# A change to a kernel

A Trainium2 kernel in raw Bass. Each change is traced through the code before it is run; then its result is given, and at the end why.

## The inputs

From the reference program:

~~~python
D_MODEL = 1024
BATCH = 1
SEQ = 256
DEPTH = 2
N_MIXERS = 2
N_SELF_HEADS = 12
N_MEM_HEADS = 4
HEAD_DIM = 64
SELF_WIDTH = N_SELF_HEADS * HEAD_DIM
MEM_WIDTH = N_MEM_HEADS * HEAD_DIM
MIX_WIDTH = SELF_WIDTH + MEM_WIDTH
N_MEM = 256
D_FF = -(-8 * D_MODEL // (3 * 256)) * 256
FOX_Q_BLOCK = 128
MOBA_BLOCK = 256
MOBA_TOPK = 3
MOBA_Q_CHUNK = 32
N_FOX_LAYERS = (DEPTH + 1) // 2
N_MOBA_LAYERS = DEPTH // 2
FOX_PROJ = 3 * SELF_WIDTH + N_SELF_HEADS + MEM_WIDTH
MOBA_PROJ = 3 * SELF_WIDTH + MEM_WIDTH
NEG = -1e30
RMS_EPS = 1e-6
DEPTH_2 = 1
CHUNK = 64
Q_BLOCK = 128
EPS = 1e-6
MLA_HEADS = 8
QK_NOPE = 64
QK_ROPE = 32
QK_HEAD = QK_NOPE + QK_ROPE
V_HEAD = 64
Q_LORA = 256
KV_LORA = 128
ROPE_THETA = 10000.0
LRU_WIDTH = 1024
LRU_BLOCKS = 8
LRU_BW = LRU_WIDTH // LRU_BLOCKS
CONV_WIDTH = 4
LRU_C = 8.0
PEER_HEADS = 8
N_KEYS = 128
N_EXPERTS = N_KEYS * N_KEYS
PEER_DKEY = 256
PEER_HALF = PEER_DKEY // 2
PEER_TOPK = 16
TOKEN_BLOCK = 128
_drawn_inputs = setup_inputs
def setup_inputs(seed=0):
    out = dict(first_inputs(seed))
    for name, value in second_inputs(seed + 1).items():
        if name != "x":
            out[name + "_2"] = value
    return out
def setup_inputs(seed=0):
    import zlib
    import numpy as np
    out = dict(_drawn_inputs(seed))
    spreads = {}
    factors = {'norm_mix': 3.374,
     'norm_mem': 8.0,
     'b_ada_2': 2.693,
     'norm1_g_2': 8.0,
     'q_a_norm_g_2': 8.0,
     'kv_a_norm_g_2': 8.0,
     'q_norm_g_2': 8.0,
     'k_norm_g_2': 8.0,
     'conv_b_2': 5.206,
     'b_rg_2': 30.474,
     'b_ig_2': 21.498,
     'norm2_g_2': 44.634}
    for name, (base, spread) in spreads.items():
        noise = np.random.default_rng([zlib.crc32(name.encode()), seed]).standard_normal(out[name].shape)
        drawn = base * np.exp(spread * noise) if base else spread * noise
        out[name] = __import__('jax').numpy.asarray(drawn.astype(out[name].dtype))
    for name, factor in factors.items():
        out[name] = (out[name] * factor).astype(out[name].dtype)
    return out
~~~

## The kernel

This version passes the check below. Parts that the changes do not touch are left out, as marked.

~~~python
from contextlib import ExitStack
import numpy as np
import concourse.bass as bass
from concourse import mybir
P = 128
T = 256
NB = T // P
D = 1024
KC = D // P
FF = 2816
NF = FF // P
HEADS = 12
ITEMS = 32
DH = 64
QKH = 96
NOPE, ROPE = 64, 32
MH = 8
LAG = 3
RING = 6
ADA_SLOTS = 3
ADA_FF0 = ADA_SLOTS * (NF - 4) // 2
SPLITS = 3
DMAU = 2
# ... lines 24 to 29 stand in the diff
EPS = 1e-6
LRU_C = 8.0
F32 = mybir.dt.float32
F32R = mybir.dt.float32r
U32 = mybir.dt.uint32
I32 = mybir.dt.int32
ALU = mybir.AluOpType
ACT = mybir.ActivationFunctionType
AXX = mybir.AxisListType.X
LAYER_TILES = [21, 20]
PAIRS = 4
FUSED = (("qm", 0, 0), ("qm", 1, 1), ("q", 0, 1), ("k", 0, 1), ("v", 0, 1), ("v", 1, 0),
         ("q", 1, 1), ("k", 1, 1), ("q", 2, 1), ("k", 2, 1), ("v", 2, 0), ("v", 3, 0),
         ("q", 3, 1), ("k", 3, 1), ("q", 4, 1), ("k", 4, 1), ("v", 4, 0), ("v", 5, 0),
         ("q", 5, 1), ("k", 5, 1), ("wo", 0, 1), ("wo", 1, 1)) + tuple(("wo", c, 0) for c in range(2, KC))
FREE_STEPS = (5, 10, 11, 17)
PAIR_ORDER = (6, 7, 0, 1, 2, 3, 4, 5)
HELD = 3
EARLY = 6
FQ_BANK = 1
NORM_BANK = 3
ROPE_BANK = 6
WARM = 6
STARTING = 13
PROJ_UNITS = [33, 32]
LAYER_AT = [0, PROJ_UNITS[0] + 3 * NF]
FUSED_AT = [LAYER_AT[0] + 5, LAYER_AT[1] + 4]
def stream_order():
    order = []
    for layer in range(2):
        at, gate = LAYER_AT[layer], 1 - layer
        first = {"q": at + 4 + gate, "k": at + 10 + gate, "v": at + 16 + gate, "qm": at + 22 + gate, "wo": at + 24 + gate}
        order += list(range(at, at + 4 + gate))
        order += [first[kind] + c for kind, c, _ in FUSED]
        order += list(range(at + PROJ_UNITS[layer], at + PROJ_UNITS[layer] + 3 * NF))
    order += list(range(LAT_AT, WA_AT))
    order += [WA_AT + 3 * pair for pair in range(4)]
    order += [WA_AT + 3 * pair + 1 + o for pair in range(4) for o in range(2)]
    order += list(range(WO2_AT, N_UNITS))
    return order
def tile_banks(layer):
    names = [("km", 0), ("km", 1), ("vm", 1)] + [("gate", 0)] * (1 - layer)
    names += [(kind, c) for kind, c, _ in FUSED if kind != "v" or c % 2]
    return {name: a % 4 for a, name in enumerate(names)}
def second_banks():
    names = [("lat", 0), ("lat", 1), ("lat", 2)] + [("lx", c) for c in range(KC)]
    names += [("uq", a) for a in range(4)] + [("ukv", a) for a in range(4)]
    names += [("gate", c) for c in range(KC)] + [("lru", c) for c in range(KC)]
    for c in range(16):
        names.append(("merge", c))
        if c < 4:
            names += [("qk", 2 * c), ("qk", 2 * c + 1)]
    names += [(kind, c) for kind in ("wa", "wl", "wo") for c in range(KC)]
    return {name: a % 4 for a, name in enumerate(names)}
def group_steps():
    steps, at = [], 0
    for _, _, k in FUSED:
        steps.append(at if k else None)
        at += k
    return steps
QUERY_AT = (2, 6)
EARLY_ROWS = 4
SCORES_AT = 8
NATURAL_AT = (2, 4, 6, 8)
GATE_AT = (10, 12)
LAT_AT = sum(LAYER_TILES) + 2 * PAIRS + 2 * (KC + 3 * NF)
LX_AT = LAT_AT + 3
GATE2_AT = LX_AT + KC
MERGE_AT = GATE2_AT + KC
WA_AT = MERGE_AT + 16
WL_AT = WA_AT + 4
WO2_AT = WL_AT + KC
SPLIT_UNITS = WO2_AT + KC
N_UNITS = SPLIT_UNITS + 16
SIDE = 10
N_UNITS += N_UNITS % DMAU
GROUP_FROM = 4
LATE_GROUPS = 5
LX_TAKEN = sum(LAYER_TILES) + 3
LATENT_TAKEN = LX_TAKEN + KC + 1 + 8
RGIG_TAKEN = LATENT_TAKEN + KC + KC
QUERIES_FROM = RGIG_TAKEN + 16 + 4
SCORES_FROM = QUERIES_FROM + 3
FINAL_TAKEN = SCORES_FROM + 8 * 3 + 4 + 2
COLS = {}
_at = 0
for _name, _n in (("norm_mix0", 8), ("norm_mix1", 8), ("norm_mem0", 8), ("norm_mem1", 8), ("norm_ffn0", 8),
                  ("norm_ffn1", 8), ("norm_final", 8), ("norm1", 8), ("norm2", 8), ("q_a", 2), ("kv_a", 1),
                  ("conv_w", 32), ("conv_b", 8), ("b_rg", 8), ("b_ig", 8), ("lam", 8), ("b_ada", 48),
                  ("b_f", 1)):
    COLS[_name] = _at
    _at += _n
N_COLS = _at
CONST = {}
_at = 0
for _name, _n in (("ident", P), ("ones", T), ("causal", T), ("chunked", T), ("dist", T),
                  ("pick", HEADS * P), ("iota", 16), ("freq", 16)):
    CONST[_name] = _at
# ... lines 128 to 134 stand in the diff
        def beneath(name, shape):
            with nc.sbuf_tensor(name, shape, F32R) as t:
                return [t[:, a] for a in range(shape[1])]
        def sem(name):
            return ctx.enter_context(nc.semaphore(name))
        ring = sb("ring", [P, RING * D])
        X = sb("X", [P, KC, T])
        X2L, = beneath("x2_lo", [P, 1, KC, T])
        XN = sb("XN", [P, KC, T])
        rope_split, = beneath("rope_split", [P, 1, 2, KC, ROPE])
        WKRH, WKRL = rope_split[:, 0], rope_split[:, 1]
        WKR = rope_split
        MEM = sb("MEM", [P, KC, T])
        RECH, = beneath("rec_hi", [P, 1, KC, T])
        SQ = sb("SQ", [P, KC, T])
        attn_split, = beneath("attn_split", [P, 1, 4, KC, T])
        YL, YH = attn_split[:, 2], attn_split[:, 3]
        wide_splits = attn_split[:, 0].rearrange("p c t -> p (c t)")
        MEML, MEMH = beneath("mem_split", [P, 2, KC, T])
        xg_split, = beneath("xg_split", [P, 1, 4 * KC * T])
        XGH = xg_split[:, 4096:4096 + KC * (T + 2)].rearrange("p (c t) -> p c t", c=KC)
        XGL = attn_split[:, 0]
        attn = sb("attn", [P, 4 * KC * T])
        QT = attn[:, 0:2048].rearrange("p (c t) -> p c t", c=KC)
        KT = attn[:, 4096:6144].rearrange("p (c t) -> p c t", c=KC)
        V = attn[:, 6144:8192].rearrange("p (b e) -> p b e", b=NB)
        HT = attn[:, 2048:4096].rearrange("p (c t) -> p c t", c=KC)
        HH = MEMH
        early_splits = beneath("early_splits", [P, 2, 2 * D])
        late_f32r, = beneath("late_f32r", [P, 1, 4, KC, T])
        RECL = late_f32r[:, 3]
        late = sb("late", [P, 8192])
        LG = late[:, 4096:6144].rearrange("p (c t) -> p c t", c=KC)
        MN = late[:, 6144:8192].rearrange("p (c t) -> p c t", c=KC)
        XC = MN
        XH, XL = beneath("x_split", [P, 2, KC, T])
        mid = sb("mid", [P, 8 * 259 + 4 * 768])
        LX = mid[:, 0:8 * 259].rearrange("p (c t) -> p c t", c=KC)
        QKN = mid[:, 8 * 259:8 * 259 + 4 * 768].rearrange("p (s e) -> p s e", s=4)
        TH = mid[:, 0:KC * T].rearrange("p (c t) -> p c t", c=KC)
        X2H, = beneath("x2_hi", [P, 1, KC, T])
        ada = sb("ada", [P, 2 * D])
        ada_parts = [ada[:, 0:D], ada[:, D:2 * D], late[:, 5120:6144]]
        FH, FL = beneath("product_split", [P, 2, 2, T])
        soft = sb("soft", [P, 12 * T])
        SC = soft[:, 4 * T:8 * T].rearrange("p (s t) -> p s t", s=4)
        PR = soft[:, 8 * T:12 * T].rearrange("p (s t) -> p s t", s=4)
        PT = soft[:, 0:4 * T].rearrange("p (s t) -> p s t", s=4)
        SG = SC[:, 0:2, :]
        GS = SC[:, 2:4, :]
        US = PR[:, 2:4, :]
        FXH, FXL = attn_split[:, 2], attn_split[:, 3]
        start_units = soft[:, 0:P]
        XU = soft[:, 0:KC * 2 * (P + 1)].rearrange("p (c b t) -> p c b t", c=KC, b=NB)
        FA = PR
        late_split, = beneath("late_split", [P, 1, 2 * D])
        latw = sb("latw", [P, 2 * MH * QKH + MH * 128])
        splits = early_splits
        con = sb("con", [P, N_CONST])
        col = sb("col", [P, N_COLS])
        gains = sb("gains", [P, 2, QKH])
        cs = late[:, 4096:5120]
        pos_i = sb("pos_i", [P, NB], I32)
        wkr = sb("wkr", [P, KC, ROPE])
        wuq = latw[:, 0:2 * MH * QKH].rearrange("p (k e) -> p k e", k=2)
        wukv = latw[:, 2 * MH * QKH:]
        HL, = beneath("heads_lo", [P, 1, KC, T])
        wrg = sb("wrg", [P, KC, P])
        wig = sb("wig", [P, KC, P])
        key_split, = beneath("key_split", [P, 1, 2 * D])
        subk = sb("subk", [P, 16, NKEYS])
        RS = sb("RS", [P, T])
        RM = sb("RM", [P, T])
        mod = sb("mod", [P, 48])
        adat = sb("adat", [P, ADA_SLOTS])
        spare = sb("spare", [P, 1])
        blank = sb("blank", [P, P])
        gs1 = sb("gs1", [P, 8])
        gs2 = sb("gs2", [P, 8])
        nmax = sb("nmax", [P, 8])
        ssum = sb("ssum", [P, 8])
        rsum = sb("rsum", [P, 8])
        FY, FG, FT, FQ = (mid[:, a * T:(a + 1) * T] for a in range(16, 20))
        MG = [latw[:, c * T:(c + 1) * T] for c in range(10)]
        MG += [w[:, 2 * c:2 * c + 2, :].rearrange("p c t -> p (c t)") for w in (wrg, wig) for c in range(4)][:6]
        Y = attn[:, 4096:6144].rearrange("p (c t) -> p c t", c=KC)
        DG = soft[:, 0:2 * T]
        two_sums = sb("two_sums", [P, KC, 2])
        roots = sb("roots", [P, 6, NB])
        gsf = sb("gsf", [P, 8])
        lat_shift = sb("lat_shift", [P, 6])
        query_shift = sb("query_shift", [P, 6])
        KR = sb("KR", [P, NB, 2, ROPE])
        ang = sb("ang", [P, 8, 32])
        hs8 = sb("hs8", [P, 4, 16])
        spl = sb("spl", [P, 5, 8])
        QQ = [(ada if j < 8 else latw)[:, (j % 8) * T:(j % 8 + 1) * T] for j in range(16)]
        S = mid[:, 0:4096]
        side = [attn[:, 2048 + a * D:2048 + (a + 1) * D] for a in range(2)]
        side += [late[:, 4096 + a * D:4096 + (a + 1) * D] for a in range(4)]
        side += [mid[:, 2048 + a * D:2048 + (a + 1) * D] for a in range(2)]
        side += [MEM[:, 4 * a:4 * a + 4, :].rearrange("p c t -> p (c t)") for a in range(2)]
        XNAT = ring[:, 0:2048].rearrange("p (b d) -> p b d", b=NB)
# ... lines 238 to 243 stand in the diff
        TK2, CAND, CAND2 = (tk[:, a * T:(a + 1) * T] for a in range(1, 4))
        small = tk[:, 1024:1536]
        EQ = soft[:, KC * 2 * (P + 1):KC * 2 * (P + 1) + 2 * T]
        PROD = tk[:, 1536:2048]
        pk_i = sb("pk_i", [P, 112], U32)
        idx = sb("idx", [P, 3, EXPK], U32)
        dot = sb("dot", [P, 2, EXPK])
        gel = sb("gel", [P, 8])
        wts = sb("wts", [P, 8])
        gexp = sb("gexp", [P, 2, 20])
        prob = sb("prob", [P, 2, EXPK])
        best2 = sb("best2", [P, 2, EXPK])
        ident = con[:, CONST["ident"]:CONST["ident"] + P]
        ones = con[:, CONST["ones"]:CONST["ones"] + T]
        causal = con[:, CONST["causal"]:CONST["causal"] + T]
        chunked = con[:, CONST["chunked"]:CONST["chunked"] + T]
        dist = con[:, CONST["dist"]:CONST["dist"] + T]
        iota16 = con[:, CONST["iota"]:CONST["iota"] + 16]
        freq = con[:, CONST["freq"]:CONST["freq"] + 16]
        def colv(name, c=0):
            return col[:, COLS[name] + c:COLS[name] + c + 1]
        PS = ctx.enter_context(nc.psum_tensor("PS", [P, 8, 512], F32))
        H2N = [PS[:, 4 + 2 * b:6 + 2 * b, :].rearrange("p a e -> p (a e)") for b in range(NB)]
        unit_landed = [sem(f"unit_landed{s}") for s in range(RING)]
        units_begun = sem("units_begun")
        hi_ready = sem("hi_ready")
        split_begun = sem("split_begun")
        mh_ready, ml_ready = sem("mh_ready"), sem("ml_ready")
        xh_ready, xl_ready = sem("xh_ready"), sem("xl_ready")
        fh_ready, fl_ready = sem("fh_ready"), sem("fl_ready")
        latent_loaded = sem("latent_loaded")
        blank_set, units_set = sem("blank_set"), sem("units_set")
        mem_landed = sem("mem_landed")
        cols_loaded, x_loaded, setup_loaded = sem("cols_loaded"), sem("x_loaded"), sem("setup_loaded")
        const_loaded = sem("const_loaded")
        ada_landed = [sem(f"ada_landed{s}") for s in range(ADA_SLOTS)]
        ada_used = sem("ada_used")
        x_updated = sem("x_updated")
        tile_for = {"act": sem("tile_for_act"), "vec": sem("tile_for_vec"), "res": sem("tile_for_residual"),
                    "std": sem("sum_for_std")}
        took = {"act": sem("act_took"), "vec": sem("vec_took"), "res": x_updated, "std": sem("std_ready")}
        residual_squared, summed = sem("residual_squared"), sem("summed")
        squared, normed, mem_normed = sem("squared"), sem("normed"), sem("mem_normed")
        vec_step, act_step = sem("vec_step"), sem("act_step")
        fgate_logs, fcum_ready = sem("fgate_logs"), sem("fcum_ready")
        scores_ready, masked, rowmax = sem("scores_ready"), sem("masked"), sem("rowmax")
        exp_done, p_ready, pt_ready, pt_copied = sem("exp_done"), sem("p_ready"), sem("pt_ready"), sem("pt_copied")
        pv_done, heads_ready, heads_lo = sem("pv_done"), sem("heads_ready"), sem("heads_lo")
        down_part = sem("down_part")
        sums_set, pair_sums, root, mean_ready, diag_set, spread, rs_copied = (
            sem("sums_set"), sem("pair_sums"), sem("root"), sem("mean_ready"), sem("diag_set"), sem("spread"), sem("rs_copied"))
        rope_hi, rope_lo = sem("rope_hi"), sem("rope_lo")
        rech_ready, recl_ready, yh_ready, yl_ready = sem("rech_ready"), sem("recl_ready"), sem("yh_ready"), sem("yl_ready")
        keys_loaded, scaled = sem("keys_loaded"), sem("scaled")
        gained, shift_set = sem("gained"), sem("shift_set")
        query_made, query_scaled = sem("query_made"), sem("query_scaled")
        krope_set, qk_squared = sem("krope_set"), sem("qk_squared")
        gate_scaled, up_scaled = sem("gate_scaled"), sem("up_scaled")
        gate_ready, up_ready, silu_done, ff_ready, down_done = (
            sem("gate_ready"), sem("up_ready"), sem("silu_done"), sem("ff_ready"), sem("down_done"))
        c_ready, angle_ready, trig_ready = sem("c_ready"), sem("angle_ready"), sem("trig_ready")
        lora_normed = sem("lora_normed")
        gsf_set, shift2_set = sem("gsf_set"), sem("shift2_set")
        odd_squared = sem("odd_squared")
        lat_made, lat_scaled = sem("lat_made"), sem("lat_scaled")
        hsq_ready, hstd_ready, qk_normed = sem("hsq_ready"), sem("hstd_ready"), sem("qk_normed")
        lam_ready, sp_exp, sp_ln, sp_ready = sem("lam_ready"), sem("sp_exp"), sem("sp_ln"), sem("sp_ready")
        conv_ready, decay_ready, one_m_ready, root_ready, rec_ready = (
            sem("conv_ready"), sem("decay_ready"), sem("one_m_ready"), sem("root_ready"), sem("rec_ready"))
        y_ready, g2diag = sem("y_ready"), sem("g2diag")
        idx_ready, best_ready, gexp_ready, prob_ready, dot_ready, gelu_ready, w_ready = (
            sem("idx_ready"), sem("best_ready"), sem("gexp_ready"), sem("prob_ready"), sem("dot_ready"), sem("gelu_ready"),
# ... lines 316 to 321 stand in the diff
        half_summed = sem("half_summed")
        result_ready, stored = sem("result_ready"), sem("stored")
        def counts():
            awaited, made = {}, {}
            def due(s, k=1):
                awaited[s.name] = awaited.get(s.name, 0) + k
                return awaited[s.name]
            def one(s, k=1):
                made[s.name] = made.get(s.name, 0) + k
                return 1
            def own(s):
                return made[s.name]
            return due, one, own
        def fills_wait(u):
            return u in [at + len(FUSED) - KC + HELD for at in FUSED_AT]
        def split_of(u):
            if fills_wait(u):
                return wide_splits
            if u % SPLITS < 2:
                return splits[u % SPLITS]
            return late_split if u < LAT_AT else key_split if u < WA_AT else wide_splits
        def raw(u):
            return ring[:, (u % RING) * D:(u % RING + 1) * D]
        def hi_of(u):
            return split_of(u)[:, 0:D]
        def lo_of(u):
            return split_of(u)[:, D:2 * D]
        groups = [[(pair, b) for pair in PAIR_ORDER for b in range(NB)]] * 2
        groups.append([(pair, b) for pair in range(4) for b in range(NB)])
        group_base = [0, 16, 32]
        MEM_GROUPS = 4
        mask_base = [-MEM_GROUPS, 12 - MEM_GROUPS, 24]
        group_at = group_steps()
        banks = [tile_banks(0), tile_banks(1), second_banks()]
        def ff_bank(layer, which, par):
            return (1 - layer + 2 * which + par) % 4
        def early_bank(j, b):
            return 2 + j % 2 - 2 * b
        def masks_by(layer, g):
            return mask_base[layer] + g + 1
        def low_heads(layer, pair):
            return HL[:, pair, :] if layer < 2 else MEMH[:, 4 + pair, :]
        def keys_of(pair, b):
            return T if pair >= 6 else P * (b + 1)
        def two(t, g, nk):
            return t[:, 2 * (g % 2):2 * (g % 2) + 2, 0:nk]
        def score_banks(nk):
            return PS[:, 4:6, 0:nk]
        def halves(bank, nk):
            return PS[:, bank, :].rearrange("p (s t) -> p s t", s=2)[:, :, 0:nk]
        block = ctx.enter_context(nc.Block())
        @block.sync
        def _(sp):
            order = stream_order()
            def unit_rows(a, i=None):
                if i is None:
                    return wstream[a // DMAU][:, (a % DMAU) * D:(a % DMAU + 1) * D]
                return wstream[bass.ds(i * (RING // DMAU) + a // DMAU, 1)].rearrange("o p e -> (o p) e")[
                    :, (a % DMAU) * D:(a % DMAU + 1) * D]
            def load(u, a, i=None):
                sp.dma_start(ring[:, (u % RING) * D:(u % RING + 1) * D], unit_rows(a, i)).then_inc(unit_landed[u % RING], 16)
            for layer in range(2):
                at = LAYER_AT[layer]
                for u in range(at, at + PROJ_UNITS[layer]):
                    if u == 0:
                        sp.wait_ge(mem_landed, 16)
                    if u == 2:
                        sp.wait_ge(x_loaded, 16)
                    if u == RING:
                        sp.dma_start(con[:], const).then_inc(const_loaded, 16)
                    if u >= RING:
                        sp.wait_ge(units_begun, u - RING + 1)
                    load(u, order[u])
                at += PROJ_UNITS[layer]
                with sp.Fori(0, 3 * NF // RING) as i:
                    for m in range(RING):
                        sp.wait_ge(units_begun, i * RING + (at + m - RING + 1))
                        load(at + m, at + m, i)
            def load_side(pair):
                for j in range(2 * pair, 2 * pair + 2):
                    sp.dma_start(side[j], unit_rows(order[SPLIT_UNITS + j])).then_inc(query_landed[pair], 16)
            for u in range(LAT_AT, SPLIT_UNITS + 16 - SIDE):
                if u == WL_AT + RING:
                    sp.wait_ge(rec_ready, KC)
                    load_side(3)
                    load_side(4)
                    load_side(1)
                if u == WO2_AT + RING:
                    sp.wait_ge(split_begun, WL_AT + 1)
                    load_side(0)
                if u == SPLIT_UNITS + RING - 1:
                    sp.wait_ge(split_begun, WO2_AT + 1)
                    load_side(2)
                sp.wait_ge(units_begun, u - RING + 1)
                load(u, order[u + SIDE] if u >= SPLIT_UNITS else order[u])
            sp.wait_ge(result_ready, 1)
            sp.dma_start(out[0], XNAT[:, 0, :]).then_inc(stored, 16)
            for g in range(2):
                sp.wait_ge(result_ready, g + 2)
                sp.dma_start(out[1][:, g * 512:(g + 1) * 512], XNAT[:, 1, g * 512:(g + 1) * 512]).then_inc(stored, 16)
            sp.wait_ge(stored, 16 * 3)
        @block.gpsimd
        def _(gp):
# ... lines 425 to 446 stand in the diff
                if i in freed_by_query:
                    gp.wait_ge(query_made, freed_by_query[i])
                if i >= SLOTS:
                    gp.wait_ge(row_used, i - SLOTS + 1)
                gp.indirect_dma_start(UV[i % SLOTS], None, expert_uv,
                                      bass.IndirectOffsetOnAxis(ap=idx[:, n % 3, k:k + 1], axis=0)
                                      ).then_inc(row_landed[i % SLOTS], 16)
            for i in range(ROWS):
                row(i)
        @block.tensor
        def _(pe):
            due, one, own = counts()
            free = {}
            made = {"act": 0, "vec": 0, "res": 0, "std": 0}
            unit = [0]
            def begin(bank):
                if bank in free:
                    pe.wait_ge(*free[bank])
            def handed(bank, by):
                made[by] += 1
                free[bank] = (took[by], made[by])
                return 1
            def slot_of(u):
                pe.wait_ge(unit_landed[u % RING], 16 * (u // RING + 1))
                return lambda k: ring[:, (u % RING) * D + k * P:(u % RING) * D + (k + 1) * P]
            def next_unit():
                unit[0] += 1
                return slot_of(unit[0] - 1)
            def tile_T(bank, by, src, waits=None):
                begin(bank)
                w = next_unit()
                for k in range(KC):
                    if waits is not None:
                        pe.wait_ge(waits, due(waits))
                    mm = pe.matmul(PS[:, bank, 0:T], w(k), src[:, k, :], start=(k == 0), stop=(k == KC - 1))
                    if k == 0:
                        mm.then_inc(units_begun, 1)
                mm.then_inc(tile_for[by], handed(bank, by))
            def split_T(out, u, i, xh, xl, hi_waits=None, lo_waits=None):
                pe.wait_ge(hi_ready, u + 1 if i is None else i * RING + (u + 1))
                for k in range(KC):
                    if hi_waits is not None:
                        pe.wait_ge(hi_waits, due(hi_waits))
                    mm = pe.matmul(out, hi_of(u)[:, k * P:(k + 1) * P], xh[:, k, :], start=(k == 0), stop=False)
                    if k == 0:
                        mm.then_inc(split_begun, 1)
                pe.wait_ge(units_begun, u + 1 if i is None else i * RING + (u + 1))
                for k in range(KC):
                    pe.matmul(out, lo_of(u)[:, k * P:(k + 1) * P], xh[:, k, :], start=False, stop=False)
                for k in range(KC):
                    if lo_waits is not None:
                        pe.wait_ge(lo_waits, due(lo_waits))
                    mm = pe.matmul(out, hi_of(u)[:, k * P:(k + 1) * P], xl[:, k, :], start=False, stop=(k == KC - 1))
                return mm
            def proj(bank, u, x, waits=(None, None)):
                begin(bank)
                mm = split_T(PS[:, bank, 0:T], u, None, x[0], x[1], *waits)
                mm.then_inc(tile_for["act"], handed(bank, "act"))
            def pair_half(bank, u, half, x):
                if half == 0:
                    begin(bank)
                xh, xl = x
                pe.wait_ge(hi_ready, u + 1)
                pe.wait_ge(units_begun, u + 1)
                for b in range(NB):
                    for q in range(4):
                        k = 4 * half + q
                        whi, wlo = (w[:, q * T:(q + 1) * T] for w in (hi_of(u), lo_of(u)))
                        for x, w in ((xh, whi), (xh, wlo), (xl, whi)):
                            first = b == 0 and q == 0 and w is whi and x is xh
                            mm = pe.matmul(PS[:, bank, b * T:(b + 1) * T], x[:, k, b * P:(b + 1) * P], w,
                                           start=first and half == 0, stop=(k == KC - 1 and x is xl), skip_group_check=True)
                            if first:
                                mm.then_inc(split_begun, 1)
                if half:
                    mm.then_inc(tile_for["act"], handed(bank, "act"))
# ... lines 523 to 542 left out
            def group_scores(layer, g):
# ... lines 544 to 555 left out
                rows = [slice(DH * hh, DH * hh + DH) if layer < 2 else slice(0, QKH) for hh in range(2)]
                for hh, r in enumerate(rows):
# ... lines 558 to 562 left out
                for hh, r in enumerate(rows):
# ... lines 564 to 598 left out
            def out_part(bank, u, chunks, first=False, last=False, signal=False):
                pe.wait_ge(hi_ready, u + 1)
                for w, heads in ((hi_of(u), HH), (lo_of(u), HH), (hi_of(u), HL)):
                    if first is False:
                        pe.wait_ge(units_begun, u + 1)
                    for k in chunks:
                        mm = pe.matmul(PS[:, bank, 0:T], w[:, k * P:(k + 1) * P], heads[:, k, :],
                                       start=first, stop=last and heads is HL and k == chunks[-1], skip_group_check=True)
                        if signal:
                            mm.then_inc(split_begun, 1)
                        first = signal = False
                return mm
            pair_taken = {}
            def first_block(layer):
# ... lines 613 to 656 left out
                for c in range(HELD):
# ... lines 658 to 661 left out
                    out_part(bank["wo", c], u, PAIR_ORDER[:EARLY], first=True, signal=c == 0)
# ... lines 663 to 670 left out
                out_part(bank["wo", HELD], out_at + HELD, PAIR_ORDER[:EARLY], first=True)
# ... lines 672 to 675 left out
                for c in range(HELD + 1, KC):
                    u = out_at + c
                    begin(bank["wo", c])
                    mm = out_part(bank["wo", c], u, PAIR_ORDER, first=True, last=True, signal=True)
                    mm.then_inc(tile_for["res"], handed(bank["wo", c], "res"))
            def feed_forward(layer):
# ... lines 682 to 697 left out
                def down(f, par, u, i, first=False, last=False):
# ... lines 699 to 702 left out
                    for o in range(KC):
                        out_o = PS[:, 4 + o // 2, (o % 2) * T:(o % 2 + 1) * T]
                        whi, wlo = (w[:, o * P:(o + 1) * P] for w in (hi_of(u), lo_of(u)))
                        mm = pe.matmul(out_o, whi, FH[:, par, :], start=first and o % 2 == 0, stop=False,
# ... lines 707 to 719 left out
                down(0, 0, u + 4, None, first=True)
# ... lines 721 to 725 left out
                with pe.Fori(0, (NF - 4) // 2) as i:
# ... lines 727 to 888 left out
            def key_scores(h, bank, blocks=range(NB)):
                begin(bank)
                for b in blocks:
                    for q in range(2):
                        j = 2 * h + q
                        mm = pe.matmul(PS[:, bank, b * T + q * NKEYS:b * T + (q + 1) * NKEYS],
# ... lines 895 to 968 left out
            def weigh_rows(first, last):
                with pe.Fori(0, (last - first) // SLOTS) as turn:
                    for m in range(SLOTS):
                        pe.wait_ge(row_landed[m], turn * 16 + 16 * (first // SLOTS + 1))
                        pe.wait_ge(diag_ready, turn * SLOTS + (first + m + 1))
                        for g in range(2):
                            mm = pe.matmul(PS[:, 2 * (first // (8 * EXPK)) + g, :], DIAG[:, m, :],
# ... lines 976 to 1008 left out
        def _(act):
# ... lines 1010 to 1138 left out
            def feed_forward(layer):
# ... lines 1140 to 1171 left out
                with act.Fori(0, (NF - 4) // 2) as i:
# ... lines 1173 to 1179 left out
                for f in (NF - 2, NF - 1):
                    silu(f, f % 2)
                    split_hi(u)
                    if layer == 0:
                        half = KC // 2 * (f % 2)
                        chunks_hi(MEMH, MN, mem_normed, mh_ready, range(half, half + KC // 2))
# ... lines 1186 to 1353 left out
            for j in range(2):
                shift_query(j, slice(0, P), j + 1)
            take(S[:, 0:T], PS[:, 6, 0:T])
            exp_best(0)
            for j in range(2):
                shift_query(j, slice(P, T), j + 3)
# ... lines 1360 to 1362 left out
            for j in range(2, 4):
                shift_query(j, slice(0, T), j + 3)
# ... lines 1365 to 1367 left out
            shift_query(4, slice(0, T), 7)
            for i in range(1, EARLY_ROWS):
                weight(i)
            shift_query(5, slice(0, T), 8)
# ... lines 1372 to 1391 left out
        def _(ve):
# ... lines 1393 to 1542 left out
            def ada_sum(landings, step, j, s):
                w = ada_parts[s]
                ve.wait_ge(ada_landed[s], landings)
# ... lines 1546 to 1548 left out
                ve.tensor_copy(mod[:, bass.ds(j, 1)], adat[:, s:s + 1]).then_inc(ada_used, 1)
            def modulation():
                ve.wait_ge(ada_used, 48)
# ... lines 1552 to 1558 left out
            def feed_forward(layer):
# ... lines 1560 to 1609 left out
                if layer == 0:
                    with ve.Fori(0, loops) as i:
# ... lines 1612 to 1616 left out
                    one(vec_step, ADA_FF0)
                else:
                    with ve.Fori(0, (48 - ADA_FF0) // ADA_SLOTS) as i:
                        for m in range(2):
                            looped(u, i, m)
                            for a in ((0, 1) if m == 0 else (2,)):
                                ada_sum(i * 16 + 16 * (ADA_FF0 // ADA_SLOTS + 1), i * 3 + (steps + a + 1),
                                        i * 3 + (ADA_FF0 + a), a)
                            split_lo(u + 3 * m + 2, i)
                    one(vec_step, 48 - ADA_FF0)
# ... lines 1627 to 1630 left out
                    with ve.Fori((48 - ADA_FF0) // ADA_SLOTS, loops) as i:
# ... lines 1632 to 1637 left out
                for f in (NF - 2, NF - 1):
# ... lines 1639 to 1644 left out
                    if layer == 0:
                        half = KC // 2 * (f % 2)
                        chunks_lo(MEML, MN, MEMH, mh_ready, ml_ready, range(half, half + KC // 2))
# ... lines 1648 to 1668 left out
            def trig(b, q):
# ... lines 1670 to 1672 left out
                shift = float(np.float32(np.pi / 2)) if q else 0.0
                ve.tensor_scalar(ang[:, b, q * 16:q * 16 + 16], freq, hs8[:, 0, b:b + 1], None, ALU.mult).then_inc(vec_step, one(vec_step))
                ve.wait_ge(vec_step, own(vec_step))
                ve.tensor_scalar(ang[:, 6 + b, q * 16:q * 16 + 16], ang[:, b, q * 16:q * 16 + 16],
                                      float(np.float32(1 / (2 * np.pi))), 0.25 * q, ALU.mult, ALU.add).then_inc(vec_step, one(vec_step))
# ... lines 1678 to 1683 left out
                turns = ang[:, 6 + b, q * 16:q * 16 + 16]
                two_pi = 2 * np.pi
                p1 = 6.28125
                p2 = float(np.float32(round((two_pi - p1) * 2 ** 21) / 2 ** 21))
                p3 = float(np.float32(two_pi - p1 - p2))
                for part in (p1, p2, p3):
                    dst = ang[:, 2 + b, q * 16:q * 16 + 16]
                    ve.scalar_tensor_tensor(dst, turns, -part, src, ALU.mult, ALU.add).then_inc(vec_step, one(vec_step))
# ... lines 1692 to 1696 left out
                last = ve.tensor_scalar(dst, dst, float(np.nextafter(np.float32(np.pi), np.float32(0))),
                                        -float(np.nextafter(np.float32(np.pi), np.float32(0))), ALU.min, ALU.max)
# ... lines 1699 to 1857 left out
            for c in range(16):
# ... lines 1859 to 1875 left out
                if 1 <= c <= 4:
                    q = slice(2 * (c - 1), 2 * c)
# ... lines 1878 to 1882 left out
                if 4 <= c < 4 + 4:
                    q = slice(2 * (c - 4), 2 * (c - 4) + 2)
# ... lines 1885 to 1930 left out
            def scale_query(b):
                cols = slice(b * P, (b + 1) * P)
# ... lines 1933 to 1949 left out
            def top_part(n, q):
# ... lines 1951 to 1955 left out
                src = [S[:, at + p * NKEYS:at + (p + 1) * NKEYS] for p in range(2)]
                src2 = [TK2[:, p * NKEYS:(p + 1) * NKEYS] for p in range(2)]
# ... lines 1958 to 1996 left out
                else:
                    decode(n, q - 10, slice(0, EXPK))
            def decode(n, q, ks):
# ... lines 2000 to 2019 left out
                elif q == 4:
# ... lines 2021 to 2024 left out
                    ve.scalar_tensor_tensor(small[:, 128:144][:, ks], small[:, 96:112][:, ks], float(NKEYS),
# ... lines 2026 to 2028 left out
            def first_tops():
# ... lines 2030 to 2034 left out
                for q in range(6):
                    decode(0, q, slice(0, 8))
# ... lines 2037 to 2055 left out
            def gated_sum(b, half=slice(0, 2)):
                cols = slice(half.start * 512, half.stop * 512)
                tmp = soft[:, 0:4 * T][:, cols]
                ve.tensor_tensor(tmp, PS[:, 2 * b + half.start:2 * b + half.stop, :].rearrange("p a e -> p (a e)"), G2[:, cols],
# ... lines 2060 to 2068 left out
            for n in range(GROUPS):
# ... lines 2070 to 2073 left out
                for k in range(EXPK):
                    row_dot(n * EXPK + k)
                    if n == 0 and k == 0:
                        for q in range(6):
                            decode(0, q, slice(8, EXPK))
# ... lines 2079 to 2104 left out
            gated_sum(1, slice(0, 1))
            ve.wait_ge(row_used, ROWS)
            gated_sum(1, slice(1, 2))
# ... lines 2108 to 2115 left out
def _spread(v, width):
    full = np.zeros(v.shape[:-1] + (P,), v.dtype)
    full[..., 0:width] = v
    full[..., DH:DH + width] = v
    return full
def _stream(n):
    units = []
    sw = HEADS * DH
    for layer in range(2):
        if layer == 0:
            w = n["w_in_fox"][0]
            gate, wqm = w[:, 3 * sw:3 * sw + HEADS], w[:, 3 * sw + HEADS:]
        else:
            w = n["w_in_moba"][0]
            wqm = w[:, 3 * sw:]
        kv = n["w_mem_kv"][layer]
        units += [_tiles(kv[:, 0:T]), _pairs(kv[:, T:])]
        if layer == 0:
            units.append(_tiles(_spread(gate, HEADS)))
        units += [_tiles(w[:, 0:2 * sw]), _pairs(w[:, 2 * sw:3 * sw]), _tiles(wqm), _tiles(n["w_out"][layer])]
        gate, up = _tiles(n["w_gate_up"][layer][:, :FF]), _tiles(n["w_gate_up"][layer][:, FF:])
        down = n["w_down"][layer].reshape(NF, P, D)
        ff = [gate[0], up[0]]
        for f in range(1, NF):
            ff += [gate[f], up[f], down[f - 1]]
        units.append(np.stack(ff + [down[NF - 1]]))
    w = n["w_in_2"][0]
    units += [_tiles(w[:, 0:384]), _tiles(w[:, 416:416 + 4 * D])]
    wa = n["w_o_attn_2"][0].reshape(4, P, 4, 2, P).transpose(2, 1, 3, 0, 4).reshape(4, P, D)
    wl = _tiles(n["w_o_lru_2"][0])
    for pair in range(4):
        units += [wa[pair:pair + 1], wl[2 * pair:2 * pair + 2]]
    units += [_tiles(n["w_out_2"][0]), _tiles(n["w_query_2"][0])]
    units = np.concatenate(units)
    pad = N_UNITS - units.shape[0]
    if pad:
        units = np.concatenate([units, np.zeros((pad, P, D), units.dtype)])
    return np.ascontiguousarray(units.reshape(N_UNITS // DMAU, DMAU, P, D).transpose(0, 2, 1, 3).reshape(
        N_UNITS // DMAU, P, DMAU * D))
def _constants():
    c = np.zeros((P, N_CONST), np.float32)
    q = np.arange(P)[:, None] + P
    k = np.arange(T)[None, :]
    c[:, CONST["ident"]:CONST["ident"] + P] = np.eye(P)
    c[:, CONST["ones"]:CONST["ones"] + T] = 1.0
    c[:, CONST["causal"]:CONST["causal"] + T] = np.where(k <= q, 0.0, NEG)
    c[:, CONST["chunked"]:CONST["chunked"] + T] = np.where(k // 64 <= q // 64, 0.0, NEG)
    c[:, CONST["dist"]:CONST["dist"] + T] = np.where(k <= q, k - q, NEG)
    for h in range(HEADS):
        for r in (h, DH + h):
            c[r, CONST["pick"] + h * P:CONST["pick"] + (h + 1) * P] = -1.0
    c[:, CONST["iota"]:CONST["iota"] + 16] = np.arange(16)
    power = np.power(np.float32(10000.0), np.arange(0, ROPE, 2, dtype=np.float32) / np.float32(ROPE))
    c[:, CONST["freq"]:CONST["freq"] + 16] = np.float32(1.0) / power.astype(np.float32)
    return c
def kernel(**inputs):
    import concourse.bacc as bacc
    from concourse.bass_utils import run_bass_kernel_spmd
    n = {k: np.asarray(v) for k, v in inputs.items()}
    w_in = n["w_in_2"][0]
    vectors = [n["norm_mix"][0], n["norm_mix"][1], n["norm_mem"][0], n["norm_mem"][1], n["norm_ffn"][0],
               n["norm_ffn"][1], n["norm_final"], n["norm1_g_2"][0], n["norm2_g_2"][0], n["q_a_norm_g_2"][0],
               n["kv_a_norm_g_2"][0], n["conv_w_2"][0].reshape(-1), n["conv_b_2"][0], n["b_rg_2"][0],
               n["b_ig_2"][0], n["lru_lambda_2"][0], n["b_ada_2"][0], _spread(n["b_fgate"][0], HEADS)]
    arrays = {
        "wstream": _stream(n),
        "x_t": n["x"][0].T.reshape(KC, P, T).transpose(1, 0, 2),
        "mem_t": n["mem"][0].T.reshape(KC, P, T).transpose(1, 0, 2),
        "cols": np.concatenate([_columns(v) for v in vectors], axis=1),
        "const": _constants(),
        "head_gains": np.broadcast_to(np.stack([n["q_norm_g_2"][0], n["k_norm_g_2"][0]]), (P, 2, QKH)),
        "c_rows": np.broadcast_to(n["c_2"], (P, D)),
        "positions": n["positions_2"][0].reshape(NB, P).T,
        "w_krope": w_in[:, 384:416].reshape(KC, P, ROPE).transpose(1, 0, 2),
        "w_uq": n["w_uq_2"][0].reshape(2, P, MH * QKH).transpose(1, 0, 2),
        "w_ukv": n["w_ukv_2"][0],
        "w_rg": n["w_rg_2"][0].transpose(1, 0, 2),
# ... lines 2193 to 2199 stand in the diff
    args = [nc.dram_tensor(k, v.shape, mybir.dt.from_np(v.dtype), kind="ExternalInput").ap() for k, v in arrays.items()]
    args.append(nc.dram_tensor("out", (NB, P, D), F32, kind="ExternalOutput").ap())
    two_blocks(nc, *args)
    r = run_bass_kernel_spmd(nc, [arrays], core_ids=[0])
    return r.results[0]["out"].reshape(1, T, D)
~~~

## The check

Each version is built for the chip and then run in the instruction-level simulator with its race detector on. The run must end, and the outputs must be finite and agree with the reference within bounds. A version can fail by a data race, a semaphore race, a deadlock, NaN or inf, wrong values, a read of memory that it has not written, or a refusal by the build. The simulator fills memory that was never written with NaN and refuses most reads of bytes that still belong to an earlier tile. The race detector takes semaphore waits and drains, with what follows from them, as order. Queue order serves between TensorE's matmuls and transposes, except in the row-tile case below; on another engine it does not order a compute instruction's write after an earlier compute instruction's read, whatever the distance. It also counts as data races, when nothing orders them, two engines on one PSUM bank and 32-partition quadrant, reads included; two matmuls from different row tiles of one tiling mode into one bank and quadrant; and two Pool instructions in which different Q7 cores both read or both write the same 16 partitions, the cores being counted from each operand's start partition. A wait on an engine's compute instruction covers its earlier compute instructions. Most reads of SBUF or PSUM bytes last written under another tensor's name are refused, padding included.

## Change 1, to the kernel above

~~~diff
--- before.py
+++ after.py
@@ -24,6 +24,9 @@
 EXPK = 16
 GROUPS = 16
 ROWS = GROUPS * EXPK
+JOIN_ROWS = 256
+JOINS = 2 * 128 * 128 // JOIN_ROWS
+UNDER_WAY = 3
 SLOTS = 8
 NKEYS = 128
 NEG = -1e30
@@ -128,7 +131,7 @@
     _at += _n
 N_CONST = _at
 def two_blocks(nc, wstream, x_t, mem_t, cols, const, head_gains, c_rows, positions, w_krope, w_uq, w_ukv,
-               w_rg, w_ig, sub_keys, w_ada, expert_uv, out):
+               w_rg, w_ig, sub_keys, w_ada, expert_u, expert_v, out):
     with ExitStack() as ctx:
         def sb(name, shape, dt=F32):
             return ctx.enter_context(nc.sbuf_tensor(name, shape, dt))
@@ -238,6 +241,7 @@
         G2 = ring[:, 2048:3072]
         DGATE = soft[:, 4 * T:8 * T]
         DIAG = wrg[:, :, :]
+        expert_uv = nc.dram_tensor("expert_uv", (NKEYS * NKEYS, 2 * D), F32).ap()
         UV = [t[:, 2 * D * s:2 * D * (s + 1)]
               for t, s in ((attn, 0), (attn, 2), (attn, 3), (late, 0), (late, 1), (attn, 1), (late, 2), (late, 3))]
         tk = SQ[:, :, :].rearrange("p c t -> p (c t)")
@@ -316,6 +320,7 @@
             sem("w_ready"))
         topk_step = sem("topk_step")
         query_landed = [sem(f"query_landed{k}") for k in range(SIDE // 2)]
+        tables_joined = sem("tables_joined")
         row_landed = [sem(f"row_landed{k}") for k in range(SLOTS)]
         h2_ready = sem("h2_ready")
         diag_ready, row_used = sem("diag_ready"), sem("row_used")
@@ -425,22 +430,49 @@
             gp.wait_ge(unit_landed[RING - 1], 16)
             for dst, src in ((cs, c_rows), (gains[:], head_gains), (pos_i[:], positions), (wkr[:], w_krope)):
                 gp.dma_start(dst, src).then_inc(setup_loaded, 16)
+            joined = [0]
+            def join_rows(count):
+                for c in range(joined[0], joined[0] + count):
+                    table, half = ((expert_u, slice(0, D)), (expert_v, slice(D, 2 * D)))[c % 2]
+                    rows = slice(c // 2 * JOIN_ROWS, (c // 2 + 1) * JOIN_ROWS)
+                    if c >= UNDER_WAY:
+                        gp.wait_ge(tables_joined, 16 * (c - UNDER_WAY + 1))
+                    gp.dma_start(expert_uv[rows, half], table[rows, :]).then_inc(tables_joined, 16)
+                joined[0] += count
+            def ada_and_rows(first, end):
+                at = joined[0]
+                with gp.Fori(first, end) as i:
+                    for s in range(ADA_SLOTS):
+                        gp.wait_ge(ada_used, i * ADA_SLOTS + (s + 1 - ADA_SLOTS))
+                        gp.dma_start(ada_parts[s],
+                                     w_ada[bass.ds(i * ADA_SLOTS + s, 1)].rearrange("o p e -> (o p) e")
+                                     ).then_inc(ada_landed[s], 16)
+                        if s < 2:
+                            table, half = ((expert_u, slice(0, D)), (expert_v, slice(D, 2 * D)))[s]
+                            rows = bass.ds(i * JOIN_ROWS + (at // 2 - first) * JOIN_ROWS, JOIN_ROWS)
+                            gp.wait_ge(tables_joined, i * 32 + 16 * (at + s - 2 * first - UNDER_WAY + 1))
+                            gp.dma_start(expert_uv[rows, half], table[rows, :]).then_inc(tables_joined, 16)
+                joined[0] += 2 * (end - first)
             for s in range(ADA_SLOTS):
                 gp.dma_start(ada_parts[s], w_ada[s]).then_inc(ada_landed[s], 16)
-            with gp.Fori(1, 48 // ADA_SLOTS) as i:
-                for s in range(ADA_SLOTS):
-                    gp.wait_ge(ada_used, i * ADA_SLOTS + (s + 1 - ADA_SLOTS))
-                    gp.dma_start(ada_parts[s],
-                                 w_ada[bass.ds(i * ADA_SLOTS + s, 1)].rearrange("o p e -> (o p) e")).then_inc(ada_landed[s], 16)
+            turns = 1 + ADA_FF0 // ADA_SLOTS
+            join_rows(26)
+            ada_and_rows(1, turns)
+            join_rows(30)
+            ada_and_rows(turns, 48 // ADA_SLOTS)
+            join_rows(12)
             gp.wait_ge(down_done, 2 * NF)
             for dst, src in ((wuq, w_uq), (wukv, w_ukv), (wrg[:], w_rg), (wig[:], w_ig)):
                 gp.dma_start(dst, src).then_inc(latent_loaded, 16)
+            join_rows(30)
+            assert joined[0] == JOINS
             gp.wait_ge(split_begun, WA_AT)
             gp.dma_start(subk[:], sub_keys).then_inc(keys_loaded, 16)
             freed_by_query = {5: 4, 6: 6, 7: 8}
             def row(i):
                 n, k = i // EXPK, i % EXPK
                 if i == 0:
+                    gp.wait_ge(tables_joined, 16 * JOINS)
                     gp.wait_ge(idx_ready, 1)
                 elif i == EXPK // 2 or k == 0:
                     gp.wait_ge(idx_ready, n + 2)
@@ -2193,7 +2225,8 @@
         "w_ig": n["w_ig_2"][0].transpose(1, 0, 2),
         "sub_keys": n["sub_keys_2"][0].reshape(16, NKEYS, P).transpose(2, 0, 1),
         "w_ada": n["w_ada_2"][0].T.reshape(48, P, D),
-        "expert_uv": np.concatenate([n["expert_u_2"][0], n["expert_v_2"][0]], axis=1),
+        "expert_u": n["expert_u_2"][0],
+        "expert_v": n["expert_v_2"][0],
     }
     arrays = {k: np.ascontiguousarray(v) for k, v in arrays.items()}
     nc = bacc.Bacc("TRN2", target_bir_lowering=False, num_devices=1)
~~~

### Trace

1. The diff, hunk by hunk.
 - Constants: `JOIN_ROWS = 256`, `JOINS = 2*128*128 // 256 = 128`, `UNDER_WAY = 3`.
 - Signature: the input `expert_uv` becomes `expert_u, expert_v`.
 - New internal DRAM tensor `expert_uv`, (16384, 2048) F32.
 - New semaphore `tables_joined`.
 - Pool queue: `join_rows` and `ada_and_rows` copy DRAM to DRAM. The modulation loop splits in two around them, and row 0 gains a wait on `tables_joined`.
 - Host: two arrays replace the concatenation.

2. Do the host arguments line up? The dict ends in `w_ada`, `expert_u`, `expert_v`, then `out` is appended. The signature ends in `w_ada, expert_u, expert_v, out`. The name `expert_uv` is no longer an input, so the internal tensor does not collide with one. Each table is (16384, 1024), and the halves `slice(0, D)` and `slice(D, 2*D)` reproduce the old concatenation on axis 1. The arguments agree.

3. Does the copy cover every row? `ADA_FF0 = 3*(22-4)//2 = 27`, so `turns = 1 + 27//3 = 10`. Chunks:
 - `join_rows(26)`: 0..25
 - loop 1..9: 18 chunks, 26..43
 - `join_rows(30)`: 44..73
 - loop 10..15: 12 chunks, 74..85
 - `join_rows(12)`: 86..97
 - `join_rows(30)`: 98..127

 The total is 128, so `assert joined[0] == JOINS` holds.

4. Do the loop rows match the chunk numbers? First loop, `at=26`, `first=1`: row start `i*256 + (13-1)*256`. At i=1 that is 13*256 = chunk 26//2. At i=5 it is 17*256, for chunks 34 and 35. At i=9 it is 21*256, for chunks 42 and 43. Second loop, `at=74`, `first=10`: start `i*256 + 27*256`. At i=10 it is 37*256, and at i=15 it is 42*256, for chunks 84 and 85. The last static chunk, 127, covers rows 63*256..64*256. No row is skipped or written twice, and none is out of bounds.

5. Are the ada loads altered? The trip range 1..15 is kept, split 1..9 and 10..15. `gp.wait_ge(ada_used, i * ADA_SLOTS + (s + 1 - ADA_SLOTS))` and the per-slot `ada_landed[s]` are unchanged. The first three loads still precede everything.

6. Could the added waits close a cycle? Chunk c waits only for earlier copies, whose sources are inputs and which wait for no engine. The ada waits ask for vector sums over earlier slots. Of Pool's work, those sums need only loads that Pool has already issued. `down_done` comes after both loops, as before. Nothing here makes Pool wait on its own later work.

7. Are the new operands legal? The copies are F32 to F32, DRAM to DRAM, with contiguous 4 KiB rows, issued from Pool. No cast, PSUM or SBUF partition is involved. The indirect read still takes rows of 2*D from `expert_uv`. How `nc.dram_tensor` treats a missing `kind` is not printed, and no fault is rested on it.

8. Are the table bytes written before the first gather? In `row(0)`: `gp.wait_ge(tables_joined, 16 * JOINS)` = 2048. The total of all increments is 128*16 = 2048, so only all of them together meet it. Rows 1..255 follow on the same queue after this wait. The data use is closed by that line.

9. Question: what meets the throttle waits? Statically: `if c >= UNDER_WAY: gp.wait_ge(tables_joined, 16 * (c - UNDER_WAY + 1))`. At c=3 the wait is for 16. Copies 0, 1 and 2 have been issued with nothing between them, each adding 16 to the one semaphore. Copy 0 alone can give 16; so can copy 1 alone or copy 2 alone, or parts of all three. The Trainium skill, on DMA engines, says that two DMAs through one engine or queue are not ordered in completion. It also says that two in-flight DMAs sharing one semaphore let a later one's early increments fill the count, and it asks for one semaphore per in-flight slot.

10. Does an earlier wait fix which copies count? At c=4 the wait is 32, with copies 0..3 issued and 64 possible. At c=25 it is 16*23=368, with 25 issued and 400 possible. In the first loop at i=1, s=0: `i*32 + 16*(26+0-2-3+1)` = 32+352 = 384 = 16*24, with 26 issued. In the second at i=10, s=0: 320+16*52 = 1152 = 16*72, with 74 issued. At c=127 the wait is 16*125, with 127 issued. Every throttle wait leaves at least two copies' worth of increments as surplus, and at c=3 nothing makes the wait name a definite set of copies. No other semaphore closes this at c=3: Pool waits for nothing else between copy 0 and that wait.

11. Does the lack of a data hazard excuse it? The chunks write disjoint bytes, so the throttle orders nothing that data depends on. The ambiguity is still in the wait itself: different increments can satisfy it, which is the stated definition of a semaphore race. For comparison, the other printed streams use separate semaphores: `unit_landed` per ring slot, `ada_landed` per slot, `row_landed` per slot, `query_landed` per pair. `stored` takes three increments, but its only wait is for the full total, 48.

12. Remaining places: the Pool copies touch no SBUF tile, so `side`, `ring` and `late` lifetimes do not move. `latent_loaded` still precedes the last join group, and `keys_loaded` is still gated by `split_begun`.

13. Weighing: row arithmetic, totals, the final wait and the arguments all hold, so the values would be right. The fault is the shared `tables_joined`, first met at c=3, where a wait for 16 has three unordered copies able to meet it. It is present on every schedule, since no line orders the completions of these three copies. The doubt is whether the detector regards copies on one Pool queue as ordered, or ignores a wait that protects no bytes. The forecast is a semaphore race.

Verdict before the run: it fails with a semaphore race (chance of passing: 27 in 100).

### Result

The version failed with a semaphore race.

~~~text
SemaphoreRace: Pool (I-473) waits for semaphore $219 tables_joined >= 16, which can be met by Pool (I-469) (incremented it to 16) and also by Pool (I-471) (incremented it to 48): on hardware the wait may pass after either.
~~~

## Trying a fix

Steps 9 and 10 found this fault. Copies c = 0 and c = 1 (I-469 and I-471, the likely match) were both under way on `tables_joined` when I-473 waited for 16 at c = 3. A repair must leave one unfinished copy per semaphore. `ada_and_rows` needs the same; two semaphores match its two copies per turn.

~~~diff
--- before.py
+++ after.py
@@ -27,5 +27,5 @@
 JOIN_ROWS = 256
 JOINS = 2 * 128 * 128 // JOIN_ROWS
-UNDER_WAY = 3
+UNDER_WAY = 2
 SLOTS = 8
 NKEYS = 128
@@ -321,5 +321,5 @@
         topk_step = sem("topk_step")
         query_landed = [sem(f"query_landed{k}") for k in range(SIDE // 2)]
-        tables_joined = sem("tables_joined")
+        tables_joined = [sem(f"tables_joined{k}") for k in range(UNDER_WAY)]
         row_landed = [sem(f"row_landed{k}") for k in range(SLOTS)]
         h2_ready = sem("h2_ready")
@@ -437,6 +437,6 @@
                     rows = slice(c // 2 * JOIN_ROWS, (c // 2 + 1) * JOIN_ROWS)
                     if c >= UNDER_WAY:
-                        gp.wait_ge(tables_joined, 16 * (c - UNDER_WAY + 1))
-                    gp.dma_start(expert_uv[rows, half], table[rows, :]).then_inc(tables_joined, 16)
+                        gp.wait_ge(tables_joined[c % UNDER_WAY], 16 * (c // UNDER_WAY))
+                    gp.dma_start(expert_uv[rows, half], table[rows, :]).then_inc(tables_joined[c % UNDER_WAY], 16)
                 joined[0] += count
             def ada_and_rows(first, end):
@@ -451,6 +451,6 @@
                             table, half = ((expert_u, slice(0, D)), (expert_v, slice(D, 2 * D)))[s]
                             rows = bass.ds(i * JOIN_ROWS + (at // 2 - first) * JOIN_ROWS, JOIN_ROWS)
-                            gp.wait_ge(tables_joined, i * 32 + 16 * (at + s - 2 * first - UNDER_WAY + 1))
-                            gp.dma_start(expert_uv[rows, half], table[rows, :]).then_inc(tables_joined, 16)
+                            gp.wait_ge(tables_joined[s], i * 16 + 16 * (at // 2 - first))
+                            gp.dma_start(expert_uv[rows, half], table[rows, :]).then_inc(tables_joined[s], 16)
                 joined[0] += 2 * (end - first)
             for s in range(ADA_SLOTS):
@@ -473,5 +473,6 @@
                 n, k = i // EXPK, i % EXPK
                 if i == 0:
-                    gp.wait_ge(tables_joined, 16 * JOINS)
+                    for joined_half in tables_joined:
+                        gp.wait_ge(joined_half, 16 * JOINS // UNDER_WAY)
                     gp.wait_ge(idx_ready, 1)
                 elif i == EXPK // 2 or k == 0:
~~~

Each copy now waits for every earlier increment of its own semaphore: chunk 26 for 208, chunk 74 for 592. The groups start at even chunks, so `s` names the right semaphore inside the loops. Row 0 waits for 1024 on each of two, covering all 128 copies. One more semaphore is taken, and at most two copies are under way instead of three. A fault in the internal DRAM tensor or the gather may still have been hidden, but none shows in the code. Chance of passing: 86 in 100.

The patched version passed the check.

The run confirms that two semaphores with one unfinished copy each satisfy the race detector; the patched version was not run on a chip. It cures the fault but gives up the third copy under way. The message pairs I-471 with "incremented it to 48", so it is likely copy 2, not c = 1. Nor is "must leave one unfinished copy per semaphore" general: `stored` takes three stores, awaited once at 48.

## Why change 1 failed

For a wait for at least a count that is not already known to be met, an uncounted increment large enough to stand in for a counted one is safe only if ordered after the wait or after the increments it counted. Copies under way together are ordered by neither: the Trainium skill on DMA engines says that they finish in no fixed order. Before the change `expert_uv` was an input, so there were no such copies, and the `ada_parts` loads had one semaphore per slot.

On a chip the wait is equally ambiguous, but no byte depends on it: chunks are disjoint, and the failing version's row 0 awaits 16 * 128 = 2048, the whole total. Only the pacing loosens (not run). No printed line says whether `UNDER_WAY` also guards descriptor space.

The trace in hindsight. The forecast was right, and steps 9 and 10 decided it. Their recounts hold: 384 at i = 1, 1152 at i = 10, and a surplus of two copies each time.

Step 11 has two false claims. It calls the ambiguity "the stated definition of a semaphore race", but the check names that fault without defining it; the message supplies the meaning. The other is "the other printed streams use separate semaphores". `setup_loaded` and `latent_loaded` each take four Pool copies, and each `query_landed` takes two loads. The finding rests on neither. Step 6 rests partly on left-out vector lines for the claim that, of Pool's work, sums need only issued loads. Its "which wait for no engine" is too broad: the loop copies stand on Pool's queue behind the `ada_used` waits, and the last 30 copies behind the `down_done` wait. Step 5's "still precede everything" is too broad as well: the four `setup_loaded` copies are issued before the first three loads.

The result settles step 13's doubt: the increments of these Pool copies are not treated as ordered, and a wait that protects no bytes is still judged. The patched version passed with the row arithmetic of steps 3 and 4 untouched.

To carry over. When a change paces several DMAs in flight on one semaphore, check whether each partial wait needs every increment issued so far on it. If not, and increments already known to have landed do not meet it, each increment left over must be ordered after the wait or after the increments that it counts. Otherwise different copies can meet it, even where the bytes are disjoint and the final wait takes the full total.
